# Output projection at the kernel's tail: from four 256-column groups to two 512-column groups, with the w_out tiles repacked on the host to match

A Trainium2 kernel in raw Bass, reviewed for correctness before it was run.

## The reference

~~~python
import jax, jax.numpy as jnp
from jax import lax
import numpy as np
D_MODEL = 1024
BATCH = 1
SEQ = 1024
DEPTH = 1
DEC_BATCH = 8
DEC_SEQ = 4
PAST_LEN = 8192
PAGE_SIZE = 128
N_BRANCH = 4
BRANCH_W = D_MODEL // 2
CONV_A_W = 3
A_GROUPS = 8
RET_HEADS = 4
RET_DK = BRANCH_W // RET_HEADS
RET_DV = BRANCH_W // RET_HEADS
ROPE_BASE = 10000.0
CONV_C_W = 31
C_GROUPS = 8
ML_HEADS = 4
ML_DK = BRANCH_W // ML_HEADS
CHUNK = 128
EPS = 1e-6
N_IN = 16 * BRANCH_W + 2 * ML_HEADS + N_BRANCH * D_MODEL
kernel_name = "hybrid_gated_parallel_conv_retnet_conformer_mlstm_step"
def _split_points():
    W = BRANCH_W
    sizes = [W] * 4 + [W] * 4 + [2 * W, W] + [W] * 5 + [ML_HEADS, ML_HEADS]
    return [int(v) for v in np.cumsum(sizes)]
def rmsnorm(x, g):
    xf = x.astype(jnp.float32)
    y = xf * lax.rsqrt(jnp.mean(xf * xf, axis=-1, keepdims=True) + EPS)
    return (y * g.astype(jnp.float32)).astype(x.dtype)
def layernorm(x, g, b):
    xf = x.astype(jnp.float32)
    mu = jnp.mean(xf, axis=-1, keepdims=True)
    var = jnp.mean(jnp.square(xf - mu), axis=-1, keepdims=True)
    y = (xf - mu) * lax.rsqrt(var + EPS) * g.astype(jnp.float32) + b.astype(jnp.float32)
    return y.astype(x.dtype)
def head_norm(y, g):
    yf = y.astype(jnp.float32)
    mu = jnp.mean(yf, axis=-1, keepdims=True)
    var = jnp.mean(jnp.square(yf - mu), axis=-1, keepdims=True)
    yn = ((yf - mu) * lax.rsqrt(var + EPS)).reshape(*y.shape[:-2], -1)
    return yn * g.astype(jnp.float32)
def causal_dwconv(u, buf, w):
    width = w.shape[0]
    ext = jnp.concatenate([buf.astype(u.dtype), u], axis=1)
    y = lax.conv_general_dilated(ext, w[:, None, :].astype(u.dtype), window_strides=(1,),
                                 padding="VALID", dimension_numbers=("NWC", "WIO", "NWC"),
                                 feature_group_count=u.shape[-1])
    return y, ext[:, ext.shape[1] - (width - 1):]
def rotary(x, pos):
    d = x.shape[-1]
    inv = ROPE_BASE ** (-jnp.arange(0, d, 2, dtype=jnp.float32) / d)
    ang = pos.astype(jnp.float32)[:, None] * inv[None, :]
    cos = jnp.cos(ang)[None, :, None, :]
    sin = jnp.sin(ang)[None, :, None, :]
    xf = x.astype(jnp.float32)
    x1, x2 = xf[..., : d // 2], xf[..., d // 2:]
    return jnp.concatenate([x1 * cos - x2 * sin, x1 * sin + x2 * cos], axis=-1).astype(x.dtype)
def _chunk_len(T):
    return CHUNK if T % CHUNK == 0 else T
def _to_chunks(a, L):
    b, T = a.shape[0], a.shape[1]
    return a.reshape(b, T // L, L, *a.shape[2:]).swapaxes(0, 1).astype(jnp.float32)
def retention_chunked(q, k, v, S0):
    bsz, T, H, _ = q.shape
    L = _chunk_len(T)
    log_g = jnp.log1p(-(2.0 ** (-5.0 - jnp.arange(H, dtype=jnp.float32))))
    idx = jnp.arange(L, dtype=jnp.float32)
    diff = idx[:, None] - idx[None, :]
    decay = jnp.where(diff >= 0, jnp.exp(jnp.maximum(diff, 0.0)[None] * log_g[:, None, None]), 0.0)
    q_dec = jnp.exp((idx[:, None] + 1.0) * log_g[None, :])
    k_dec = jnp.exp((L - 1.0 - idx)[:, None] * log_g[None, :])
    c_dec = jnp.exp(L * log_g)
    def step(S, inp):
        qc, kc, vc = inp
        sc = jnp.einsum('blhd,bshd->bhls', qc, kc) * decay[None]
        intra = jnp.einsum('bhls,bshe->blhe', sc, vc)
        inter = jnp.einsum('blhd,bhde->blhe', qc, S) * q_dec[None, :, :, None]
        S_new = S * c_dec[None, :, None, None] + jnp.einsum('bshd,bshe->bhde', kc * k_dec[None, :, :, None], vc)
        return S_new, intra + inter
    S, out = lax.scan(step, S0.astype(jnp.float32), (_to_chunks(q, L), _to_chunks(k, L), _to_chunks(v, L)))
    return out.swapaxes(0, 1).reshape(bsz, T, H, -1), S
def mlstm_chunked(q, k, v, i_pre, f_pre, C0, n0, m0):
    bsz, T, H, _ = q.shape
    L = _chunk_len(T)
    causal = jnp.tril(jnp.ones((L, L), dtype=bool))
    def step(carry, inp):
        C, n, m = carry
        qc, kc, vc, ic, fc = inp
        F = jnp.cumsum(jax.nn.log_sigmoid(fc), axis=1).transpose(0, 2, 1)
        ig = ic.transpose(0, 2, 1)
        logw = jnp.where(causal, F[..., :, None] - F[..., None, :] + ig[..., None, :], -jnp.inf)
        b = F + m[..., None]
        m_t = jnp.maximum(jnp.max(logw, axis=-1), b)
        wts = jnp.exp(logw - m_t[..., None])
        inter = jnp.exp(b - m_t)
        s = jnp.einsum('blhd,bshd->bhls', qc, kc) * wts
        num = jnp.einsum('bhls,bshe->bhle', s, vc) + jnp.einsum('blhd,bhde->bhle', qc, C) * inter[..., None]
        den = jnp.sum(s, axis=-1) + jnp.einsum('blhd,bhd->bhl', qc, n) * inter
        h = num / jnp.maximum(jnp.abs(den), jnp.exp(-m_t))[..., None]
        F_last = F[..., -1]
        g = F_last[..., None] - F + ig
        m_new = jnp.maximum(F_last + m, jnp.max(g, axis=-1))
        ws = jnp.exp(g - m_new[..., None])
        dec = jnp.exp(F_last + m - m_new)
        C_new = C * dec[..., None, None] + jnp.einsum('bhs,bshd,bshe->bhde', ws, kc, vc)
        n_new = n * dec[..., None] + jnp.einsum('bhs,bshd->bhd', ws, kc)
        return (C_new, n_new, m_new), h.transpose(0, 2, 1, 3)
    carry0 = (C0.astype(jnp.float32), n0.astype(jnp.float32), m0.astype(jnp.float32))
    xs = (_to_chunks(q, L), _to_chunks(k, L), _to_chunks(v, L), _to_chunks(i_pre, L), _to_chunks(f_pre, L))
    (C, n, m), h = lax.scan(step, carry0, xs)
    return h.swapaxes(0, 1).reshape(bsz, T, H, -1), C, n, m
def hybrid_layer(x, pos, buf_a, s_ret, buf_c, c_ml, n_ml, m_ml,
                 norm_g, w_in, conv_a_w, conv_c_w, conv_c_b, ln_c_g, ln_c_b,
                 ret_gn_g, ml_gn_g, ml_gate_b, w_br, w_out):
    bsz, T, _ = x.shape
    dt = x.dtype
    h = rmsnorm(x, norm_g)
    p = jnp.einsum('btd,dn->btn', h, w_in)
    (a_b, a_c, a_u, a_z, r_q, r_k, r_v, r_z, c_glu, c_z,
     m_q, m_k, m_v, m_o, m_z, m_i, m_f, g_all) = jnp.split(p, _split_points(), axis=-1)
    def heads(t, n):
        return t.reshape(bsz, T, n, -1)
    conv_a, new_buf_a = causal_dwconv(a_c * a_u, buf_a, conv_a_w)
    o_a = jax.nn.silu(a_z) * (a_b * conv_a)
    rq = rotary(heads(r_q, RET_HEADS), pos)
    rk = rotary(heads(r_k, RET_HEADS), pos) * (RET_DK ** -0.5)
    ret, new_s_ret = retention_chunked(rq, rk, heads(r_v, RET_HEADS), s_ret)
    o_r = jax.nn.silu(r_z) * head_norm(ret, ret_gn_g).astype(dt)
    glu_v, glu_g = jnp.split(c_glu, 2, axis=-1)
    conv_c, new_buf_c = causal_dwconv(glu_v * jax.nn.sigmoid(glu_g), buf_c, conv_c_w)
    conv_c = conv_c + conv_c_b.astype(dt)
    o_c = jax.nn.silu(c_z) * jax.nn.silu(layernorm(conv_c, ln_c_g, ln_c_b))
    i_pre = m_i + ml_gate_b[:ML_HEADS]
    f_pre = m_f + ml_gate_b[ML_HEADS:]
    hm, new_c, new_n, new_m = mlstm_chunked(heads(m_q, ML_HEADS), heads(m_k, ML_HEADS) * (ML_DK ** -0.5),
                                           heads(m_v, ML_HEADS), i_pre, f_pre, c_ml, n_ml, m_ml)
    hm = jax.nn.sigmoid(heads(m_o, ML_HEADS).astype(jnp.float32)) * hm
    o_m = jax.nn.silu(m_z) * head_norm(hm, ml_gn_g).astype(dt)
    branches = jnp.stack([o_a, o_r, o_c, o_m], axis=2)
    proj = jnp.einsum('btnw,nwd->btnd', branches, w_br)
    gates = jax.nn.sigmoid(g_all.reshape(bsz, T, N_BRANCH, D_MODEL))
    y = jnp.einsum('btd,de->bte', jnp.sum(gates * proj, axis=2), w_out)
    states = (new_buf_a.astype(dt), new_s_ret.astype(dt), new_buf_c.astype(dt),
              new_c.astype(dt), new_n.astype(dt), new_m.astype(dt))
    return x + y, states
def setup_inputs(seed: int = 0) -> dict:
    key = jax.random.key(seed)
    ks = jax.random.split(key, 24)
    W = BRANCH_W
    f32 = jnp.float32
    def nrm(k, shape, s):
        return jax.random.normal(k, shape, f32) * s
    return {
        "x_prompt": nrm(ks[0], (BATCH, SEQ, D_MODEL), 1.0),
        "x_sample": nrm(ks[1], (DEC_BATCH, DEC_SEQ, D_MODEL), 1.0),
        "state_conv_a": nrm(ks[2], (DEPTH, DEC_BATCH, CONV_A_W - 1, W), 1.0),
        "state_ret": nrm(ks[3], (DEPTH, DEC_BATCH, RET_HEADS, RET_DK, RET_DV), 0.1),
        "state_conv_c": nrm(ks[4], (DEPTH, DEC_BATCH, CONV_C_W - 1, W), 1.0),
        "state_mlstm_C": nrm(ks[5], (DEPTH, DEC_BATCH, ML_HEADS, ML_DK, ML_DK), 0.1),
        "state_mlstm_n": nrm(ks[6], (DEPTH, DEC_BATCH, ML_HEADS, ML_DK), 0.1),
        "state_mlstm_m": nrm(ks[7], (DEPTH, DEC_BATCH, ML_HEADS), 1.0),
        "norm_g": 1.0 + nrm(ks[8], (DEPTH, D_MODEL), 0.05),
        "w_in": nrm(ks[9], (DEPTH, D_MODEL, N_IN), D_MODEL ** -0.5),
        "conv_a_w": nrm(ks[10], (DEPTH, CONV_A_W, W), CONV_A_W ** -0.5),
        "conv_c_w": nrm(ks[11], (DEPTH, CONV_C_W, W), CONV_C_W ** -0.5),
        "conv_c_b": nrm(ks[12], (DEPTH, W), 0.02),
        "ln_c_g": 1.0 + nrm(ks[13], (DEPTH, W), 0.05),
        "ln_c_b": nrm(ks[14], (DEPTH, W), 0.02),
        "ret_gn_g": 1.0 + nrm(ks[15], (DEPTH, W), 0.05),
        "ml_gn_g": 1.0 + nrm(ks[16], (DEPTH, W), 0.05),
        "ml_gate_b": jnp.concatenate([nrm(ks[17], (DEPTH, ML_HEADS), 0.1),
                                      jnp.linspace(3.0, 6.0, ML_HEADS, dtype=f32)[None, :]
                                      + nrm(ks[18], (DEPTH, ML_HEADS), 0.1)], axis=-1),
        "w_br": nrm(ks[19], (DEPTH, N_BRANCH, W, D_MODEL), W ** -0.5),
        "w_out": nrm(ks[20], (DEPTH, D_MODEL, D_MODEL), D_MODEL ** -0.5),
        "final_g": 1.0 + nrm(ks[21], (D_MODEL,), 0.05),
    }
def reference(x_prompt, x_sample, state_conv_a, state_ret, state_conv_c, state_mlstm_C,
              state_mlstm_n, state_mlstm_m, norm_g, w_in, conv_a_w, conv_c_w, conv_c_b,
              ln_c_g, ln_c_b, ret_gn_g, ml_gn_g, ml_gate_b, w_br, w_out, final_g):
    W = BRANCH_W
    dt = x_prompt.dtype
    bp, tp = x_prompt.shape[0], x_prompt.shape[1]
    pos_p = jnp.arange(tp, dtype=jnp.int32)
    pos_s = PAST_LEN + jnp.arange(x_sample.shape[1], dtype=jnp.int32)
    z_buf_a = jnp.zeros((bp, CONV_A_W - 1, W), dt)
    z_ret = jnp.zeros((bp, RET_HEADS, RET_DK, RET_DV), jnp.float32)
    z_buf_c = jnp.zeros((bp, CONV_C_W - 1, W), dt)
    z_c = jnp.zeros((bp, ML_HEADS, ML_DK, ML_DK), jnp.float32)
    z_n = jnp.zeros((bp, ML_HEADS, ML_DK), jnp.float32)
    z_m = jnp.zeros((bp, ML_HEADS), jnp.float32)
    hp, hs = x_prompt, x_sample
    new_p = [[] for _ in range(6)]
    new_s = [[] for _ in range(6)]
    for l in range(DEPTH):
        wl = (norm_g[l], w_in[l], conv_a_w[l], conv_c_w[l], conv_c_b[l], ln_c_g[l], ln_c_b[l],
              ret_gn_g[l], ml_gn_g[l], ml_gate_b[l], w_br[l], w_out[l])
        hp, st_p = hybrid_layer(hp, pos_p, z_buf_a, z_ret, z_buf_c, z_c, z_n, z_m, *wl)
        hs, st_s = hybrid_layer(hs, pos_s, state_conv_a[l], state_ret[l], state_conv_c[l],
                                state_mlstm_C[l], state_mlstm_n[l], state_mlstm_m[l], *wl)
        for j in range(6):
            new_p[j].append(st_p[j])
            new_s[j].append(st_s[j])
    y_prompt = rmsnorm(hp, final_g)
    y_sample = rmsnorm(hs, final_g)
    sp = [jnp.stack(a, axis=0) for a in new_p]
    ss = [jnp.stack(a, axis=0) for a in new_s]
    return (y_prompt, y_sample, sp[0], ss[0], sp[1], ss[1], sp[2], ss[2],
            sp[3], ss[3], sp[4], ss[4], sp[5], ss[5])
_drawn_inputs = setup_inputs
def setup_inputs(seed=0):
    import zlib
    import numpy as np
    out = dict(_drawn_inputs(seed))
    spreads = {}
    factors = {'conv_c_b': 8.0, 'ln_c_g': 5.531, 'ln_c_b': 32.543, 'ret_gn_g': 4.073, 'ml_gn_g': 3.991}
    for name, (base, spread) in spreads.items():
        noise = np.random.default_rng([zlib.crc32(name.encode()), seed]).standard_normal(out[name].shape)
        drawn = base * np.exp(spread * noise) if base else spread * noise
        out[name] = __import__('jax').numpy.asarray(drawn.astype(out[name].dtype))
    for name, factor in factors.items():
        out[name] = (out[name] * factor).astype(out[name].dtype)
    return out
~~~

## The kernel before

This version passed the check below.

Parts that the change does not touch are left out, as marked.

~~~python
from contextlib import ExitStack
import concourse.bass as bass
from concourse import mybir
F32 = mybir.dt.float32
F32R = mybir.dt.float32r
ALU = mybir.AluOpType
ACT = mybir.ActivationFunctionType
P = 128
D = 1024
KD = D // P
TP, NB, TS = 1024, 8, 4
NS = NB * TS
T = TP + NS
BLK = T // 3
W = 512
HEADS = 4
CH = TP // P
EPS = 1e-6
KSCALE = float(P) ** -0.5
CW, AW = 31, 3
EXTW = TP + CW - 1 + NB * (TS + CW - 1)
CUEW = TP + AW - 1 + NB * (TS + AW - 1)
RING = 2
BANKS = 6
KP = 3
V_CW, V_AW, V_CB, V_LG, V_LB, V_RG, V_MG = 0, 31, 34, 35, 36, 37, 38
NV = 39
C_ID = 0
C_INT, C_WS, C_INTS, C_WSS, C_DEC, C_DECS, C_BM = 128, 132, 136, 140, 144, 148, 152
C1 = 160
C_TRI, C_MSK, C_TRIS, C_MSKS = 0, 128, 256, 288
C2 = 320
def make_plan():
# ... lines 34 to 36 left out
    def unit(kind, src, *info):
        units.append((kind, info, len(splits)))
        split_of(src, ("ring", len(units) - 1))
    def phase(group, tasks):
        first, at = len(units), 0
# ... lines 42 to 46 left out
        for u, b in blocks:
            for half in range(2):
                plan.append(("blk", u, b, half))
                if b == 2 and half:
                    plan.append(("next",))
                plan.extend(tasks.pop(at, ()))
# ... lines 53 to 60 left out
    def attention(hd):
# ... lines 62 to 65 left out
        return t
    def cols(base, h):
        return ("wa", (base + h * P) // P)
    def mlstm(h):
        return [("mq", cols(5632, h), h), ("mk", cols(6144, h), h), ("mv", cols(6656, h), h), ("mo", cols(7168, h), h)]
    def ret(h):
        return [("rq", cols(2048, h), h + 4), ("rk", cols(2560, h), h + 4), ("rv", cols(3072, h), h + 4)]
    def z(hd):
        return [("z", cols(7680, hd) if hd < 4 else cols(3584, hd - 4), hd)]
    def glu(g):
        return [("cv", cols(4096, g), g), ("cg", cols(4608, g), g)]
    def branch_a(g):
        return [("ac", cols(512, g), g), ("au", cols(1024, g), g), ("ab", cols(0, g), g), ("az", cols(1536, g), g)]
    def project(n, order):
        group = []
# ... lines 81 to 117 left out
    phase(branch_a(3) + project(0, 2), tasks)
    phase([("cz", cols(5120, g), g) for g in range(4)], {})
    body = len(plan)
    phase(project(2, 3), {})
# ... lines 122 to 125 left out
    for s in tail:
        plan.append(s)
        if s == ("next",):
            n += 1
            if 2 <= n and len(extra) < 5:
                extra.append(n)
                plan.append(("extra", len(extra) - 1))
# ... lines 133 to 135 left out
    order = []
    nxt = RING
    for s in plan:
        if s == ("next",):
# ... lines 140 to 142 left out
        if s[0] == "extra":
            order.append(("x", s[1]))
    full = [splits[i] for i in range(RING)]
    where = {i: i for i in range(RING)}
    for o in order:
        if isinstance(o, int):
            where[o] = len(full)
            full.append(splits[o])
        else:
            full.append((("wo", o[1]), ("keep", o[1])))
    for r in range(RING):
        full.append((("wo", 6 + r), ("last", r)))
    full.append((("wo", 5), ("keep", 5)))
    units = [(k, i, where[s]) for k, i, s in units]
    return units, full, plan
UNITS, SPLITS, PLAN = make_plan()
NU, NSPL = len(UNITS), len(SPLITS)
LASTG = max(u for u in range(NU) if UNITS[u][0] == "g")
FREES = {k: "A" for k in ("mq", "mo", "if", "rv", "cv", "cg", "ac", "g")}
# ... lines 162 to 172 left out
FREED = freed_counts()
# ... lines 174 to 181 left out
SGN = running(("z", "az", "cz", "cg"))
CBN = running(("cv", "ac"))
GN = running(("g",))
PN = running(("p",))
def attn(hd, c):
    return hd * (CH + 1) + c
def hybrid_step(nc, xT, xtok, ngain, wa, wg, wi, wb, wo, vec, fg, gbias, c1, c2, decay, rot, ah, chist, m0, st,
                y, sa_p, sa_s, sc_p, sc_s, o_p, o_s, om_p, om_s):
    ctx = ExitStack()
    with ctx:
# ... lines 192 to 202 left out
        def sem(name):
            return ctx.enter_context(nc.semaphore(name))
# ... lines 205 to 210 left out
        o_lo = sb("o_lo", [P, HEADS, T], F32R)
        w_hi = [sb(f"w_hi{i}", [P, D], F32R) for i in range(RING)]
        w_lo = [sb(f"w_lo{i}", [P, D], F32R) for i in range(RING)]
        stage = [sb(f"stage{i}", [P, D]) for i in range(RING)]
        cst = sb("cst", [P, C1])
        vc = sb("vc", [P, HEADS, NV])
# ... lines 217 to 303 left out
        tp = [None, tu, tu, at("tp3", [P, BLK], F32, x_at + 45184)]
        wx_hi = [at(f"wx_hi{i}", [P, D], F32R, x_at + 8192 * i) for i in range(6)]
        wx_lo = [at(f"wx_lo{i}", [P, D], F32R, x_at + 8192 * i + 4096) for i in range(6)]
        spot[0] = o_at
        xr = [sb(f"xr{i}", [P, D]) for i in range(2)]
# ... lines 309 to 314 left out
        bank = [ctx.enter_context(nc.psum_tensor(f"bank{i}", [P, 512], F32)) for i in range(BANKS)]
        tb = ctx.enter_context(nc.psum_tensor("tb", [P, 512], F32))
        pb = ctx.enter_context(nc.psum_tensor("pb", [P, 512], F32))
        ident = cst[:, C_ID:C_ID + P]
        nm_row = nc.dram_tensor("nm_row", [CH * HEADS, P], F32, kind="Internal").ap()
        xt_in = [sem(f"xt_in{i}") for i in range(6)]
        const_in = sem("const_in")
        w_in = [sem(f"w_in{i}") for i in range(RING)]
        hi_done = sem("hi_done")
        lo_done = sem("lo_done")
# ... lines 325 to 389 left out
        fin_lo = sem("fin_lo")
        y_pe = sem("y_pe")
        y_sum = sem("y_sum")
        y_sq = sem("y_sq")
# ... lines 394 to 400 left out
        def tok(b):
            return slice(b * BLK, (b + 1) * BLK)
        def seg(c):
            return slice(c * P, c * P + P) if c < CH else slice(TP, T)
        def ext_parts(e, b, width):
            hist = width - 1
            if b < 2:
                return [(e[:, hist + b * BLK:hist + (b + 1) * BLK], slice(0, BLK), None)]
            tail = e[:, TP + hist:].rearrange("p (n t) -> p n t", n=NB)
            return [(e[:, hist + 2 * BLK:hist + TP], slice(0, BLK - NS), None), (tail[:, :, hist:], slice(BLK - NS, BLK), NB)]
        def cut(ap, s, n):
            return ap[:, s] if n is None else ap[:, s].rearrange("p (n t) -> p n t", n=n)
# ... lines 413 to 417 left out
        def src_of(s):
            kind, i = s
            return {"wa": wa, "wg": wg, "wi": wi, "wb": wb, "wo": wo}[kind][i]
        def dst_of(d, n):
            kind, i = d
            if kind == "keep":
                return wx_hi[i][:, :], wx_lo[i][:, :]
            s = (NU + i) % RING if kind == "last" else i % RING
            return w_hi[s][:, 0:n], w_lo[s][:, 0:n]
        def walk(handlers):
# ... lines 428 to 448 left out
        def _(sp):
            def tile(n):
                ap = src_of(SPLITS[n][0])
                sp.dma_start(stage[n % RING][:, 0:ap.shape[-1]], ap).then_inc(w_in[n % RING], 16)
            for i in range(6):
                b, k0 = i // 2, 4 * (i % 2)
# ... lines 455 to 464 left out
            for n in range(2, NSPL):
                sp.wait_ge(lo_done, n - RING + 1)
                tile(n)
                if n == 2:
                    sp.wait_ge(hn_dve, 3)
                    sp.wait_ge(hn_pool, 3)
                    sp.dma_start(cst2[:, :], c2).then_inc(late_in, 16)
            sp.wait_ge(blk_done, 3 * NU)
            sp.wait_ge(olo_done, 16)
            sp.dma_start(fgb[:, :], fg.partition_broadcast(P)).then_inc(late_in, 16)
# ... lines 475 to 480 left out
        def _(pe):
# ... lines 482 to 484 left out
            def mean(b):
                if b == 0:
                    for i in range(2):
                        keep_busy((12, 5)[i])
                        pe.wait_ge(half_sum, i + 1)
                        mm = pe.matmul(tb[:, 0:BLK], ones[:, :], sq[0][:, 4 * i, :], start=(i == 0), stop=(i == 1))
                    mm.then_inc(ss_done, 1)
                    return
                for k in range(KD):
                    if k % 4 == 0:
                        pe.wait_ge(sq_done, 2 * b + k // 4 + 1)
                    mm = pe.matmul((pb if b == 1 else bank[5])[:, 0:BLK], ones[:, :],
                                   sq[b % 2][:, k, :], start=(k == 0), stop=(k == KD - 1))
                mm.then_inc(ss_done, 1)
            pe.wait_ge(ones_set, 1)
            mean(0)
# ... lines 501 to 503 left out
            def blk(u, b, half):
# ... lines 505 to 513 left out
                if u == 0:
                    pe.wait_ge(hl_dve, b + 1)
                    pe.wait_ge(hl_pool, b + 1)
                if kind == "p" and b == 0 and info[1] == 0:
                    pe.wait_ge(olo_done, 4 * info[0] + 4)
                if n >= BANKS:
# ... lines 520 to 522 left out
            def blk_half(u, b, half):
# ... lines 524 to 526 left out
                for k in range(nk // 2 * half, nk // 2 * (half + 1)):
                    hi = w_hi[u % RING][:, k * P:(k + 1) * P]
                    lo = w_lo[u % RING][:, k * P:(k + 1) * P]
                    out = bank[n % BANKS][:, 0:BLK]
                    pe.matmul(out, hi, a_hi[:, k, tok(b)], start=(k == 0), stop=False)
                    pe.matmul(out, hi, a_lo[:, k, tok(b)], start=False, stop=False)
                    mm = pe.matmul(out, lo, a_hi[:, k, tok(b)], start=False, stop=(k == nk - 1))
                if half:
                    mm.then_inc(blk_done, 1)
            def m1():
                pe.wait_ge(gate_act, 1)
                for c in range(CH + 1):
                    r = P if c < CH else NS
                    mm = pe.transpose(tb[0:r, 8 * c:8 * c + 8], gif[0:8, seg(c)], ident[0:8, 0:8])
                mm.then_inc(gate_pe, 1)
            def m3():
                pe.wait_ge(gate_dve, 3)
# ... lines 544 to 556 left out
            def m6():
# ... lines 558 to 561 left out
                for h in range(HEADS):
                    mm = pe.matmul(tb[:, 192 + 8 * h:200 + 8 * h], ident[0:4, h:h + 1].to_broadcast([4, P]), dms[:, :],
                                   start=True, stop=True)
                mm.then_inc(gate_pe, 1)
            def m7():
                pe.wait_ge(gate_dve, 7)
                pe.transpose(pb[:, 0:32], nm[:, :], ident[0:32, 0:32])
                for i in range(3):
                    mm = pe.transpose(pb[0:NS, 32 + 4 * i:36 + 4 * i], rs[:, i, :], ident[0:4, 0:4])
                mm.then_inc(gate_pe, 1)
            def mws():
                pe.wait_ge(gate_dve, 8)
                for h in range(HEADS):
                    mm = pe.matmul(pb[0:NS, h * NS:(h + 1) * NS], ident[0:4, h:h + 1].to_broadcast([4, NS]), rs[:, 0, :],
                                   start=True, stop=True)
                mm.then_inc(gate_pe, 1)
            def tiles(hd):
                q = qkv[hd % 2]
# ... lines 580 to 587 left out
                        pe.wait_ge(gate_dve, 17)
                    else:
                        pe.wait_ge(pt_used, 3 * hd)
                else:
                    pe.wait_ge(kv_ready, attn(hd, c))
                    pe.wait_ge(sw_ready, attn(hd, c))
                pe.transpose(tb[0:r, 0:P], k[:, s], ident)
                pe.transpose(tb[0:r, P:2 * P], v[:, s], ident)
                if hd < 4:
                    pe.transpose(tb[0:r, 2 * P:3 * P], o[:, s], ident)
                pe.matmul(tb[0:r, 3 * P:3 * P + r], k[:, s], q[:, s], start=True, stop=True).then_inc(tb_ready, 1)
            def b(hd, c):
                q, _, _, _ = tiles(hd)
                e, n = width(hd), attn(hd, c)
                pe.wait_ge(kv_ready, n + 1)
                pe.wait_ge(sw_ready, n + 1)
                if n:
                    pe.wait_ge(num_done, n)
                if c == 0:
                    pe.wait_ge(cn_final, 2 * hd + 1)
                    if hd:
                        pe.wait_ge(pt_used, 3 * hd)
                pe.matmul(pb[:, 0:e], sw[:, :], v1[:, 0:e], start=True, stop=True)
                if c:
                    pe.matmul(pb[:, P + 1:P + 1 + e], q[:, seg(c)], cn[hd % 2][:, 0:e], start=True, stop=True)
                pe.matmul(pb[:, 258:258 + e], kw[:, :], v1[:, 0:e], start=True,
                          stop=True).then_inc(pb_ready, 1)
            def as_(hd):
                a(hd, CH)
            def bs1(hd):
                e, n = width(hd), attn(hd, CH)
                pe.wait_ge(kv_ready, n + 1)
                pe.wait_ge(sw_ready, n + 1)
                pe.wait_ge(num_done, n)
                pe.wait_ge(smp_in, 16 * (hd + 1))
                pe.matmul(pb[0:NS, 0:e], sw[:, 0:NS], v1s[:, 0:e], start=True, stop=True)
                for i in range(NB):
                    pe.matmul(pb[0:NS, P + 1:P + 1 + e], qm[:, NS * i:NS * i + NS], smp[:, i, 0:e], start=(i == 0), stop=(i == NB - 1))
                pe.wait_ge(kx_ready, hd + 1)
                state_half(hd, 0)
            def state_half(hd, half):
                e = width(hd)
                for i in range(4):
                    out = tb[:, 129 * i:129 * i + e] if i < 3 else pb[:, 258:258 + e]
                    mm = pe.matmul(out, kx[:, 4 * half + i, :], v1s[:, 0:e], start=True, stop=True)
                mm.then_inc(upd_ready, 1)
            def bs2(hd):
                pe.wait_ge(upd_done, 2 * hd + 1)
                state_half(hd, 1)
            def pt(hd, half):
                pe.wait_ge(norm_done, hd + 1)
                if half == 0:
                    pe.wait_ge(upd_done, 2 * hd + 2)
                    for g, t in ((0, tb), (1, pb)):
                        for c in range(4):
                            mm = pe.transpose(t[:, c * P:(c + 1) * P], rt[:, 4 * g + c, 0:P], ident)
                        mm.then_inc(pt_ready, 1)
                else:
                    pe.wait_ge(pt_used, 3 * hd + 1)
                    pe.transpose(tb[:, 0:NS], rt[0:NS, CH, 0:P], ident[0:NS, 0:NS]).then_inc(pt_ready, 1)
            def ln1(b):
                pe.wait_ge(pt_used, 24)
                pe.wait_ge(ln_dve, 4 * b + 1)
                pe.matmul(tb[:, 0:BLK], ones[:, :], lnsq[:, 0, :], start=True, stop=True).then_inc(ln_pe, 1)
            def ln2(b):
                pe.wait_ge(ln_dve, 4 * b + 3)
                pe.matmul(pb[:, 0:BLK], ones[:, :], lnsq[:, 0, :], start=True, stop=True).then_inc(ln_pe, 1)
            walk({"blk": blk, "m1": m1, "m3": m3, "m4": m4, "m5": m5, "m6": m6, "m7": m7, "mws": mws,
                  "a": a, "b": b, "as": as_, "bs1": bs1, "bs2": bs2, "pt": pt, "ln1": ln1, "ln2": ln2})
            ring = bank + [tb, pb]
            pe.wait_ge(lo_done, NSPL - 3)
            for i in range(9):
                s = seg(i) if i < 8 else slice(T - P, T)
                pe.wait_ge(fin_lo, i + 3)
                if i < 3:
                    for n in range(3 * NU - BANKS, 3 * NU):
                        if n % BANKS // 2 == i:
                            pe.wait_ge(freed[FREED[n][0]], FREED[n][1])
                if i >= 4:
                    pe.wait_ge(y_sum, 2 * (i - 3))
                for q in range(4):
                    out = ring[2 * (i % 4) + q // 2][:, 256 * (q % 2):256 * (q % 2) + 256]
                    for k in range(KD):
                        if i == 0 and q == 2 and k == 4:
                            pe.wait_ge(lo_done, NSPL)
                        cols = slice(256 * (k % 4), 256 * (k % 4) + 256)
                        if q < 3:
                            hi, lo = wx_hi[2 * q + k // 4][:, cols], wx_lo[2 * q + k // 4][:, cols]
                        else:
                            slot = (NU + k // 4) % RING
                            hi, lo = w_hi[slot][:, cols], w_lo[slot][:, cols]
                        pe.matmul(out, h_hi[:, k, s], hi, start=(k == 0), stop=False)
                        pe.matmul(out, h_hi[:, k, s], lo, start=False, stop=False)
                        mm = pe.matmul(out, h_lo[:, k, s], hi, start=False, stop=(k == KD - 1))
                    if q % 2:
                        mm.then_inc(y_pe, 1)
        @block.scalar
        def _(act):
            own = Chain(act, act_step)
            nxt = [0]
            def split_hi(n):
                src, dst = SPLITS[n]
                size = src_of(src).shape[-1]
                act.wait_ge(w_in[n % RING], 16 * (n // RING + 1))
                if dst[0] == "ring" and dst[1] >= RING:
                    act.wait_ge(blk_done, place(dst[1] - RING, 2) + 1)
                if dst[0] == "last":
                    act.wait_ge(blk_done, place(NU + dst[1] - RING, 2) + 1)
                if dst == ("keep", 0):
                    act.wait_ge(olo_done, 16)
                    for s in ext_out:
                        act.wait_ge(s, 64)
                    act.wait_ge(misc_out, 64)
                if dst == ("keep", 5):
                    act.wait_ge(acc_final, 1)
                act.activation(dst_of(dst, size)[0], stage[n % RING][:, 0:size], ACT.Copy).then_inc(hi_done, 1)
            def next_():
                if nxt[0] < NSPL:
                    split_hi(nxt[0])
                    nxt[0] += 1
            def square(i):
                b, k0 = i // 2, 4 * (i % 2)
                act.wait_ge(xt_in[i], 16)
                if b == 2:
                    act.wait_ge(ss_done, 1)
                act.activation(sq[b % 2][:, k0:k0 + 4, :], xt[:, b, k0:k0 + 4, :], ACT.Square).then_inc(sq_done, 1)
            def root(b):
                act.wait_ge(ss_done, b + 1)
                act.activation(rstd_b[:, tok(b)], (tb, pb, bank[5])[b][:, 0:BLK], ACT.Sqrt, scale=0.5,
                               bias=eps[:, :]).then_inc(sqrt_done, 1)
            def upper(b):
                for ready, ks in ((hn_pool, slice(0, KP)), (hn_dve, slice(KP, KD))):
                    act.wait_ge(ready, b + 1)
                    act.activation(h_hi[:, ks, tok(b)], xt[:, b, ks, :], ACT.Copy).then_inc(hh_done, 1)
            def gain(b):
                act.wait_ge(sq_done, 2 * b + 1)
                for k in range(KP):
                    mul = act.activation(xt[:, b, k, :], xt[:, b, k, :], ACT.Copy, scale=ng[:, k:k + 1])
                mul.then_inc(hg_act, 1)
            act.wait_ge(ones_set, 2)
            own(act.activation(ss[:, 0, 1:2], eps[:, :], ACT.Sqrt))
            square(0)
            square(1)
            act.wait_ge(ng_in, 16)
            gain(0)
            next_()
            root(0)
            square(2)
            square(3)
            gain(1)
            upper(0)
            root(1)
            next_()
            square(4)
            square(5)
            gain(2)
            upper(1)
            root(2)
            upper(2)
            def sigmoid_to_sg(u, b, src):
                n = SGN[(u, b)]
                if n >= 2:
                    act.wait_ge(sg_used, n - 1)
                act.activation(sg[n % 2][:, :], src, ACT.Sigmoid).then_inc(sg_ready, 1)
            def blk(u, b):
                kind, info, _ = UNITS[u]
                n = place(u, b)
                ps = bank[n % BANKS][:, 0:BLK]
                if kind in ("mk", "mv", "rq", "rk", "au", "ab", "p"):
                    return
                act.wait_ge(blk_done, n + 1)
                if kind == "if":
                    if b == 0:
                        act.wait_ge(const_in, 64)
                    act.activation(gif[0:8, tok(b)], ps[0:8, :], ACT.Identity, bias=gb[:, :]).then_inc(freed["A"], 1)
                elif kind in ("mq", "mo", "rv"):
                    hd = info[0]
                    dst = {"mq": qkv[hd % 2][:, 0], "mo": ob[hd % 2][:, :], "rv": qkv[hd % 2][:, 2]}[kind]
                    act.activation(dst[:, tok(b)], ps, ACT.Copy).then_inc(freed["A"], 1)
                    if kind in ("mo", "rv") and b == 2:
                        act.wait_ge(freed["A"], FREED[n][1])
                        act.sem_inc(qkv_act, 1)
                elif kind in ("z", "az", "cz"):
                    if kind == "z" and b == 0 and 3 <= info[0] < 7:
                        act.wait_ge(qkv_dve, info[0] + 2)
                    sigmoid_to_sg(u, b, ps)
# ... lines 774 to 782 left out
                elif kind == "g":
                    m = GN[(u, b)]
                    if m >= 3:
                        act.wait_ge(gs_used, m - 2)
                    if info[1] == 0 and info[0] >= 2:
                        act.wait_ge(olo_done, 4 * info[0] + 4)
                    act.activation(gs[info[0]][:, tok(b)], ps, ACT.Sigmoid).then_inc(freed["A"], 1)
# ... lines 790 to 807 left out
            def a(hd, c):
# ... lines 809 to 819 left out
                if hd < 4:
                    if c == 0 and hd:
                        act.wait_ge(norm_done, hd)
                    own(act.activation(so[0:r, c, :], tb[0:r, 2 * P:3 * P], ACT.Sigmoid))
# ... lines 824 to 879 left out
            def blk_and_out(u, b, half):
# ... lines 881 to 883 left out
                kind, info, _ = UNITS[u]
                if b == 2 and kind in ("az", "cz"):
                    g = info[0]
                    split_out((8 if kind == "az" else 12) + g, ta if kind == "az" else cc[g], g)
            def fin_first(part):
                act.wait_ge(blk_done, place(LASTG, 2) + 1)
                act.wait_ge(acc_done, 21 + part)
                for i in range(2):
                    ks = slice(7 * part, 7 + part)
                    act.activation(h_hi[:, ks, seg(i)], acc[:, ks, seg(i)], ACT.Copy).then_inc(fin_hi, 1)
            walk({"fin": fin_first, "blk": blk_and_out, "next": next_, "extra": lambda i: next_(), "m1": m1, "m2": m2, "m7": m7, "mw": mw,
# ... lines 895 to 917 left out
        def _(pool):
            nxt = [0]
            def split_lo(n):
                src, dst = SPLITS[n]
                size = src_of(src).shape[-1]
                hi, lo = dst_of(dst, size)
                pool.wait_ge(hi_done, n + 1)
                pool.tensor_tensor(lo, stage[n % RING][:, 0:size], hi.bitcast(F32), ALU.subtract).then_inc(lo_done, 1)
            def next_():
                if nxt[0] < NSPL:
# ... lines 928 to 967 left out
            def blk(u, b, half):
# ... lines 969 to 971 left out
                g = info[0] if info else 0
                if kind == "z" and b == 0 and g == 2:
                    pool.wait_ge(gate_act, 13)
                    pool.dma_start(tab[:, :], rot).then_inc(tab_in, 16)
                if kind == "cg" and b == 2:
                    if g == 0:
                        pool.dma_start(ext[0][:, TP + CW - 1:].rearrange("p (n t) -> p n t", n=NB)[:, :, 0:CW - 1],
# ... lines 979 to 983 left out
                    pool.dma_start(sc_s[:, g], e[:, TP + CW - 1:].rearrange("p (n t) -> p n t", n=NB)[:, :, TS:]).then_inc(ext_out[g % 2], 16)
                if kind == "cv" and b == 0 and g >= 1:
                    if g == 1:
                        pool.dma_start(ahist[:, :, :, :], ah).then_inc(ahist_in, 16)
# ... lines 988 to 991 left out
                    pool.dma_start(ext[g % 2][:, TP + CW - 1:].rearrange("p (n t) -> p n t", n=NB)[:, :, 0:CW - 1],
                                   chist[:, g]).then_inc(hist_in, 16)
                if b == 2 and kind in ("az", "cz"):
                    split_out((8 if kind == "az" else 12) + g, ta if kind == "az" else cc[g], g)
                    if kind == "az" and g == 3:
                        pool.wait_ge(cao_done, 4)
                        pool.dma_start(sa_p, cao[:, :, 0:2]).then_inc(misc_out, 16)
# ... lines 999 to 1018 left out
        def _(dve):
            own = Chain(dve, dve_step)
            TT = dve.tensor_tensor
# ... lines 1022 to 1080 left out
            def blk(u, b, half):
# ... lines 1082 to 1099 left out
                elif kind in ("rq", "rk"):
# ... lines 1101 to 1103 left out
                    rotate(ps, qkv[hd % 2][:, 0 if kind == "rq" else 1, tok(b)], b, n)
                    if kind == "rk" and b == 2:
                        dve.sem_inc(qkv_dve, 1)
                elif kind == "z":
                    hd, m = info[0], SGN[(u, b)]
                    dve.wait_ge(sg_ready, m + 1)
                    if b == 0 and hd:
                        dve.wait_ge(olo_done, hd)
                    TT(zs[:, tok(b)], ps, sg[m % 2][:, :], ALU.mult).then_inc(sg_used, 1)
# ... lines 1113 to 1254 left out
            def m5():
# ... lines 1256 to 1258 left out
                for c in range(CH):
                    s = slice(4 * c, 4 * c + 4)
                    own(TT(mrow[:, 36 + 4 * c:40 + 4 * c], mrow[:, s], row[:, s], ALU.max))
                    own.wait()
# ... lines 1263 to 1274 left out
            def m7():
# ... lines 1276 to 1279 left out
                own.wait()
                a32 = slice(0, 32)
                s4 = slice(32, 36)
                own(TT(ex[:, 0, a32], nmt[:, a32], mb[:, 0:32], ALU.add))
                own(TT(ex[:, 1, :], nmt[:, :], ff[:, :], ALU.subtract))
# ... lines 1285 to 1407 left out
            def pt(hd, half):
                gain = vc[:, hd % 4, (V_MG if hd < 4 else V_RG):(V_MG if hd < 4 else V_RG) + 1]
                parts = [(tb, slice(0, 512)), (pb, slice(512, 1024))] if half == 0 else [(tb, slice(TP, T))]
                for i, (t, s) in enumerate(parts):
                    dve.wait_ge(pt_ready, 3 * hd + 1 + i + 2 * half)
# ... lines 1413 to 1466 left out
            def fin_first(part):
                for i in range(2):
                    ks = slice(7 * part, 7 + part)
                    dve.wait_ge(fin_hi, 2 * part + i + 1)
                    TT(h_lo[:, ks, seg(i)], acc[:, ks, seg(i)], h_hi[:, ks, seg(i)].bitcast(F32), ALU.subtract).then_inc(fin_lo, 1)
            walk({"fin": fin_first, "blk": blk, "m1": m1, "m2": m2, "m3": m3, "m4": m4, "m5": m5, "m6": m6, "m7": m7, "mw": mw, "mws": mws,
                  "a": a, "b": b, "as": as_, "bs1": bs1, "bs2": bs2, "pn": pn, "pr": pr, "pt": pt, "tap": tap,
                  "ln0": ln0, "ln1": ln1, "ln2": ln2, "ln3": ln3})
            own.wait()
            dve.sem_inc(acc_final, 1)
            def fin(i):
                s = seg(i)
                dve.wait_ge(fin_hi, i + 3)
                TT(h_lo[:, :, s], acc[:, :, s], h_hi[:, :, s].bitcast(F32), ALU.subtract).then_inc(fin_lo, 1)
            dve.wait_ge(late_in, 32)
            for i in range(9):
                if i + 2 < 9:
                    fin(i + 2)
                dve.wait_ge(xr_in[i % 2], 16 * (i // 2 + 1))
                if i >= 2:
                    dve.wait_ge(y_sq, i - 1)
                for q in range(2):
                    dve.wait_ge(y_pe, 2 * i + q + 1)
                    s = slice(512 * q, 512 * q + 512)
                    TT(yt[i % 2][:, s], (bank + [tb, pb])[2 * (i % 4) + q][:, :], xr[i % 2][:, s], ALU.add).then_inc(y_sum, 1)
                dve.wait_ge(y_act, i + 1)
                dve.reciprocal(ss[:, i, 1:2], ss[:, i, 1:2]).then_inc(y_rec, 1)
                dve.wait_ge(y_rec, i + 1)
                if i >= 2:
                    dve.wait_ge(y_out[i % 2], 16 * (i // 2))
                dve.scalar_tensor_tensor(yo[i % 2][:, :], yt[i % 2][:, :], ss[:, i, 1:2], fgb[:, :], ALU.mult,
                                         ALU.mult).then_inc(y_done, 1)
def _constants(np):
    f = np.float32
    log_g = np.log1p(-(2.0 ** (-5.0 - np.arange(HEADS))))
    t = np.arange(P)
    ts = np.arange(NS) % TS
    seq = np.arange(NS) // TS
    c1 = np.zeros((P, C1), f)
    c1[:, C_ID:C_ID + P] = np.eye(P)
    c1[:, C_INT:C_INT + 4] = np.exp((t[:, None] + 1.0) * log_g)
    c1[:, C_WS:C_WS + 4] = np.exp((P - 1.0 - t)[:, None] * log_g) * KSCALE
    c1[:NS, C_INTS:C_INTS + 4] = np.exp((ts[:, None] + 1.0) * log_g)
    c1[:NS, C_WSS:C_WSS + 4] = np.exp((TS - 1.0 - ts)[:, None] * log_g) * KSCALE
    c1[:, C_DEC:C_DEC + 4] = np.exp(P * log_g)
    c1[:, C_DECS:C_DECS + 4] = np.exp(TS * log_g)
    c1[:NS, C_BM:C_BM + NB] = seq[:, None] == np.arange(NB)
    causal = t[:, None] <= t[None, :]
    causal_s = (seq[:, None] == seq[None, :]) & (ts[:, None] <= ts[None, :])
    c2 = np.zeros((P, C2), f)
    c2[:, C_TRI:C_TRI + P] = causal
    c2[:, C_MSK:C_MSK + P] = np.where(causal, 3e38, -1e30)
    c2[:NS, C_TRIS:C_TRIS + NS] = causal_s
    c2[:NS, C_MSKS:C_MSKS + NS] = np.where(causal_s, 3e38, -1e30)
    decay = np.zeros((HEADS, P, P + NS), f)
    for h in range(HEADS):
        decay[h, :, :P] = np.where(causal, np.exp(np.maximum(t[None, :] - t[:, None], 0) * log_g[h]), 0) * KSCALE
        decay[h, :NS, P:] = np.where(causal_s, np.exp(np.maximum(ts[None, :] - ts[:, None], 0) * log_g[h]), 0) * KSCALE
    pos = np.concatenate([np.arange(TP), 8192 + ts]).astype(f)
    inv = f(10000.0) ** (-np.arange(0, P, 2, dtype=f) / f(P))
    ang = (inv.astype(f)[:, None] * pos[None, :]).astype(f).astype(np.float64)
    rot = np.concatenate([np.cos(ang), np.sin(ang)], 0).astype(f)
    return {"c1": c1, "c2": c2, "decay": decay, "rot": rot}
def kernel(x_prompt, x_sample, state_conv_a, state_ret, state_conv_c, state_mlstm_C, state_mlstm_n, state_mlstm_m,
           norm_g, w_in, conv_a_w, conv_c_w, conv_c_b, ln_c_g, ln_c_b, ret_gn_g, ml_gn_g, ml_gate_b, w_br, w_out,
           final_g):
    import numpy as np
    import concourse.bacc as bacc
    from concourse.bass_utils import run_bass_kernel_spmd
    def arr(x):
        return np.asarray(x)
    def feat(x):
        x = np.moveaxis(x, -1, 0)
        return np.moveaxis(x.reshape(HEADS, P, *x.shape[1:]), 0, 1)
    x = np.concatenate([arr(x_prompt)[0], arr(x_sample).reshape(NS, D)])
    w = arr(w_in)[0]
    def tiles(m, c):
        k, n = m.shape
        return m.reshape(k // P, P, n // c, c).transpose(2, 1, 0, 3).reshape(n // c, P, k // P * c)
    vec = np.concatenate([arr(conv_c_w)[0], arr(conv_a_w)[0], arr(conv_c_b), arr(ln_c_g), arr(ln_c_b), arr(ret_gn_g),
                          arr(ml_gn_g)])
    states = np.zeros((8, P, NB, P + 1), np.float32)
    states[0:4, :, :, 0:P] = arr(state_mlstm_C)[0].transpose(1, 2, 0, 3)
    states[0:4, :, :, P] = arr(state_mlstm_n)[0].transpose(1, 2, 0)
    states[4:8, :, :, 0:P] = arr(state_ret)[0].transpose(1, 2, 0, 3)
    wo = arr(w_out)[0].reshape(2, 4, P, 4, 256).transpose(3, 0, 2, 1, 4).reshape(8, P, D)
    ins = {
        "xT": x.T.reshape(KD, P, 3, BLK).transpose(2, 1, 0, 3), "xtok": x, "ngain": arr(norm_g)[0].reshape(KD, P).T,
        "wa": tiles(w[:, 0:8192], P), "wg": tiles(w[:, 8200:], P), "wi": tiles(w[:, 8192:8320], P),
        "wb": np.concatenate([tiles(arr(w_br)[0, n], P) for n in range(4)]), "wo": wo, "vec": feat(vec),
        "fg": arr(final_g), "gbias": arr(ml_gate_b).T,
    }
    k = _constants(np)
    ins |= {"c1": k["c1"], "c2": k["c2"], "decay": k["decay"], "rot": k["rot"]}
    ins |= {"ah": feat(arr(state_conv_a)[0]), "chist": feat(arr(state_conv_c)[0]), "m0": arr(state_mlstm_m)[0].T,
            "st": states}
    outs = {"y": (T, D), "sa_p": (P, HEADS, 2), "sa_s": (P, HEADS, 16), "sc_p": (P, HEADS, CW - 1),
            "sc_s": (P, HEADS, NB, CW - 1), "o_p": (8, P, P + 1), "o_s": (8, P, NB, P + 1), "om_p": (1, HEADS),
            "om_s": (HEADS, NB)}
    nc = bacc.Bacc("TRN2", target_bir_lowering=False, num_devices=1)
    arrays, args = {}, {}
    for name, a in ins.items():
        a = np.ascontiguousarray(a)
        arrays[f"in_{name}"] = a
        args[name] = nc.dram_tensor(f"in_{name}", a.shape, F32, kind="ExternalInput").ap()
    for name, shape in outs.items():
        args[name] = nc.dram_tensor(f"out_{name}", shape, F32, kind="ExternalOutput").ap()
    hybrid_step(nc, **args)
    r = run_bass_kernel_spmd(nc, [arrays], core_ids=[0]).results[0]
    o = {name: r[f"out_{name}"] for name in outs}
    def back(a, *shape):
        a = a.reshape(P, HEADS, *shape)
        return np.ascontiguousarray(a.transpose(2, 3, 1, 0).reshape(1, shape[0], shape[1], W))
    os_ = o["o_s"].transpose(2, 0, 1, 3)
    c = np.ascontiguousarray
    return (c(o["y"][:TP]).reshape(1, TP, D), c(o["y"][TP:]).reshape(NB, TS, D),
            back(o["sa_p"], 1, 2), back(o["sa_s"], NB, 2),
            c(o["o_p"][4:, :, :P])[None, None], c(os_[:, 4:, :, :P])[None],
            back(o["sc_p"], 1, CW - 1), back(o["sc_s"], NB, CW - 1),
            c(o["o_p"][:4, :, :P])[None, None], c(os_[:, :4, :, :P])[None],
            c(o["o_p"][:4, :, P])[None, None], c(os_[:, :4, :, P])[None],
            o["om_p"].reshape(1, 1, HEADS), c(o["om_s"].T).reshape(1, NB, HEADS))
~~~

## The change

The last matmul stage multiplies the gated sum by `w_out` in two passes of 512 output columns per token segment instead of four passes of 256. Each accumulation group then fills one whole PSUM bank, and the stage issues half as many matmuls for the same arithmetic. The host lays `w_out` out as eight tiles, each holding two contraction blocks of 512 columns, so the six resident tiles and the two ring slots keep their sizes and their load order.

~~~diff
--- before.py
+++ after.py
@@ -664,24 +664,23 @@
                         if n % BANKS // 2 == i:
                             pe.wait_ge(freed[FREED[n][0]], FREED[n][1])
                 if i >= 4:
                     pe.wait_ge(y_sum, 2 * (i - 3))
-                for q in range(4):
-                    out = ring[2 * (i % 4) + q // 2][:, 256 * (q % 2):256 * (q % 2) + 256]
+                for q in range(2):
+                    out = ring[2 * (i % 4) + q][:, :]
                     for k in range(KD):
-                        if i == 0 and q == 2 and k == 4:
+                        if i == 0 and q == 1 and k == 4:
                             pe.wait_ge(lo_done, NSPL)
-                        cols = slice(256 * (k % 4), 256 * (k % 4) + 256)
-                        if q < 3:
-                            hi, lo = wx_hi[2 * q + k // 4][:, cols], wx_lo[2 * q + k // 4][:, cols]
+                        t, cols = 4 * q + k // 2, slice(512 * (k % 2), 512 * (k % 2) + 512)
+                        if t < 6:
+                            hi, lo = wx_hi[t][:, cols], wx_lo[t][:, cols]
                         else:
-                            slot = (NU + k // 4) % RING
+                            slot = (NU + t) % RING
                             hi, lo = w_hi[slot][:, cols], w_lo[slot][:, cols]
                         pe.matmul(out, h_hi[:, k, s], hi, start=(k == 0), stop=False)
                         pe.matmul(out, h_hi[:, k, s], lo, start=False, stop=False)
                         mm = pe.matmul(out, h_lo[:, k, s], hi, start=False, stop=(k == KD - 1))
-                    if q % 2:
-                        mm.then_inc(y_pe, 1)
+                    mm.then_inc(y_pe, 1)
         @block.scalar
         def _(act):
             own = Chain(act, act_step)
             nxt = [0]
@@ -1548,9 +1547,9 @@
     states = np.zeros((8, P, NB, P + 1), np.float32)
     states[0:4, :, :, 0:P] = arr(state_mlstm_C)[0].transpose(1, 2, 0, 3)
     states[0:4, :, :, P] = arr(state_mlstm_n)[0].transpose(1, 2, 0)
     states[4:8, :, :, 0:P] = arr(state_ret)[0].transpose(1, 2, 0, 3)
-    wo = arr(w_out)[0].reshape(2, 4, P, 4, 256).transpose(3, 0, 2, 1, 4).reshape(8, P, D)
+    wo = arr(w_out)[0].reshape(4, 2, P, 2, 512).transpose(3, 0, 2, 1, 4).reshape(8, P, D)
     ins = {
         "xT": x.T.reshape(KD, P, 3, BLK).transpose(2, 1, 0, 3), "xtok": x, "ngain": arr(norm_g)[0].reshape(KD, P).T,
         "wa": tiles(w[:, 0:8192], P), "wg": tiles(w[:, 8200:], P), "wi": tiles(w[:, 8192:8320], P),
         "wb": np.concatenate([tiles(arr(w_br)[0, n], P) for n in range(4)]), "wo": wo, "vec": feat(vec),
~~~

## The check

The check is the build for the chip, then a run in the instruction-level simulator with its race detector on. The run must end, and the outputs must be finite and agree with the reference within bounds. The ways it can end:

A. it passes
B. a data race: two accesses to the same memory (SBUF, PSUM or DRAM) that nothing orders, a PSUM bank conflict among them
C. a semaphore race: a wait that different increments can meet, or an increment or clear that is not ordered with a wait and can change what the wait sees
D. deadlock or hang: instructions wait on each other for ever, whether the build finds the cycle, the simulator stops, or the run times out
E. NaN or inf turns up in an output or on the way
F. wrong values: finite, but they differ from the reference by more than the check allows
G. a read of memory that was never written or still holds another tile's data, or an access out of bounds
H. the build refuses the kernel: no space, an operand or instruction that the hardware rules do not allow, or a check of the builder such as low-precision accumulation
I. the chip stops the program with an error

## The review, before the run

**Host layout against device indices (safe).** `reshape(4, 2, P, 2, 512).transpose(3, 0, 2, 1, 4)` puts column half q and contraction block k in tile `4*q + k//2`, at columns `512*(k%2)`. The device uses the same expression for `t` and `cols`. Each tile is still [128, 1024], so DMA and split sizes do not change.

**Ring slots (safe).** Tiles 6 and 7 go to `(NU + i) % RING` with i = 0, 1. The kernel now reads `(NU + t) % RING` with t = 6, 7. RING is 2, so the parity is the same.

**PSUM (safe).** Each output is [128, 512] fp32, which is exactly one 2 KiB bank. The Trainium skill's TensorE page allows 512 moving columns. Each bank now holds one accumulation group instead of two consecutive ones. Segment 0 uses banks 0 and 1, which the `n % BANKS // 2 == i` wait frees. Reuse from i = 4 is held by `y_sum` at `2 * (i - 3)`.

**`y_pe` (safe).** The old code incremented on q = 1 and q = 3. The new code increments on q = 0 and q = 1, which is again two per segment. DVE's wait for `2 * i + q + 1` still means bank q is complete.

**Weight tiles against `lo_done` (doubtful).** `make_plan` ends the split list with wo 6, wo 7 and wo 5, in that order. They are splits NSPL-3, NSPL-2 and NSPL-1. `pe.wait_ge(lo_done, NSPL - 3)` therefore covers only wo 0 to 4. Everything later depends on `pe.wait_ge(lo_done, NSPL)`.

In the old loop that wait stood at q = 2, k = 4. The tile index there was 2*2 + 1 = 5, the first read of wo 5. The new wait stands at q = 1, k = 4. The tiles for segment 0, q = 1 are:
- k = 0, 1: t = 4, covered by NSPL-3.
- k = 2, 3: t = 5, before the full wait.
- k = 4, 5: t = 6, after the wait.
- k = 6, 7: t = 7, after the wait.

Six matmuls in segment 0 therefore read `wx_hi[5]` and `wx_lo[5]` with only NSPL-3 guaranteed. ACT writes `wx_hi[5]` in `split_hi` and Pool writes `wx_lo[5]` in `split_lo`.

**Can another edge order them?**
- `fin_lo >= 3` is met by the first increment of DVE's `fin_first(1)`, inside `walk`.
- The wo 5 split on ACT waits for `acc_final`, which DVE raises only after `walk` returns. The `fin_lo` edge is thus earlier than the write.
- The `freed` waits concern block evacuations inside the walk, also earlier.
- Segment 0 has no `y_sum` wait.
- PE program order adds nothing, since the full wait comes after these reads.

No visible edge puts either write before those reads. Some ACT lines after the walk are not shown, but the `acc_final` wait fixes the earliest place of this split.

**Timing.** In streamed columns the first wo 5 read is where it was: 60×256 = 30×512. A schedule might land the tile in time, but that is not an ordering. A race detector should object whatever the values. If PE runs early, it multiplies by old contents of the reused x region.

**Numerics (safe apart from that).** The three products hi·hi, hi·lo and lo·hi, and the order over k, are unchanged.

**Least trust:** `if i == 0 and q == 1 and k == 4`. The first read of tile 5 is at k = 2.

A 4%, B 88%, C 1%, D 1%, E 1%, F 3%, G 1%, H 1%, I 0%
Forecast: B

## The result

The version failed with a data race.

~~~text
RaceCondition: Single-core race (core 0)
READ(wx_hi5_148) without proper synchronization with prior op WRITE(wx_hi5_148) which is Activation instruction #693, but this READ is only synchronized with Activation instructions through #691.
Prior Instruction I-12735 : ACT Activation wait:S[acc_final]>=1 out=[dt.float32r@wx_hi5_148_set:[[1024, 128], [1, 1024]]] in=[dt.float32@stage0_58_set:[[1024, 128], [1, 1024]], 0, 1, 0] func=ActivationFunctionType.Copy  update:S[hi_done]++1
Current Instruction I-10367 :  PE Matmult out=[dt.float32@bank1_set:[[512, 128], [1, 512]]] in=[dt.float32r@wx_hi5_148_set:[[1024, 128], [1, 512]], dt.float32r@h_hi_49_set+2112:[[8448, 128], [1, 128]]] start_tensor_calc=False stop_tensor_calc=False tile_size=(128, 128) tile_position=(0, 0) 
  Fi
~~~

## The repair

A later version passed the same check. Against the failing version:

~~~diff
--- before.py
+++ after.py
@@ -662,19 +662,19 @@
                 if i < 3:
                     for n in range(3 * NU - BANKS, 3 * NU):
                         if n % BANKS // 2 == i:
                             pe.wait_ge(freed[FREED[n][0]], FREED[n][1])
                 if i >= 4:
                     pe.wait_ge(y_sum, 2 * (i - 3))
                 for q in range(2):
                     out = ring[2 * (i % 4) + q][:, :]
                     for k in range(KD):
-                        if i == 0 and q == 1 and k == 4:
+                        if i == 0 and q == 1 and k == 2:
                             pe.wait_ge(lo_done, NSPL)
                         t, cols = 4 * q + k // 2, slice(512 * (k % 2), 512 * (k % 2) + 512)
                         if t < 6:
                             hi, lo = wx_hi[t][:, cols], wx_lo[t][:, cols]
                         else:
                             slot = (NU + t) % RING
                             hi, lo = w_hi[slot][:, cols], w_lo[slot][:, cols]
                         pe.matmul(out, h_hi[:, k, s], hi, start=(k == 0), stop=False)
                         pe.matmul(out, h_hi[:, k, s], lo, start=False, stop=False)
~~~

## Why

**What the tool names.** The operands place the read exactly.
- `h_hi` is 8448 elements per partition, which is 8 × 1056, so `h_hi_49_set+2112` is contraction block k = 2 (2 × 1056) at token 0, segment i = 0.
- The output fills `bank1` from column 0. With i = 0, `ring[2 * (i % 4) + q]` gives q = 1.
- The weight operand is the first 512 columns of `wx_hi5`. This agrees with `t, cols = 4 * q + k // 2, slice(512 * (k % 2), 512 * (k % 2) + 512)`, which gives t = 5 and columns 0 to 511.

Of the three matmuls at k = 2, only the first pairs `h_hi` with `hi`. It is the first read of tile 5 anywhere in the stage.

**Why nothing orders it.** The split list ends with wo 6, wo 7, wo 5. `pe.wait_ge(lo_done, NSPL - 3)` therefore covers every split except those three. Tile 5 becomes safe only at `pe.wait_ge(lo_done, NSPL)`.

Before the change, that wait stood at q = 2, k = 4, where the tile index `2 * q + k // 4` first reaches 5. With two 512-column groups, tile 5 is first used at q = 1, k = 2, and k = 4 is the first use of tile 6. The failing version set its wait at `if i == 0 and q == 1 and k == 4`. The trips k = 2 and k = 3, six matmuls, ran ahead of it.

**Order on the other side.** The tool shows the write waiting on `acc_final`. DVE raises that only after `walk` returns. PE's wait on `fin_lo` for segment 0 asks for 3, which the first increment of `fin_first(1)` meets inside the walk. That edge comes before the write and cannot cover it.

The numbers fit. PE is ordered after ACT through #691 and the write is #693. `fin_first(1)`'s two activations and then the wo 7 split come before the wo 5 split: the `fin_lo` edge reaches the first of those activations, and the `freed` wait for the last unit's b = 1 block, which DVE raises after `fin_first(1)`, reaches the second, #691.

**The repair.** One line changes: `k == 4` becomes `k == 2`. Before that point, q = 1 reads only tile 4 (k = 0, 1), which the NSPL-3 wait covers. After it, all eight tiles are complete:
- Pool increments `lo_done` once per split, in order.
- Before each subtraction Pool waits for `hi_done`, so `lo_done` at NSPL covers ACT's copy into `wx_hi[5]` as well as Pool's write of `wx_lo[5]`.
- Segments 1 to 8 follow in PE program order.

This cures the fault, because a real semaphore edge now precedes the first use. It also puts the wait back where it stood in streamed columns: 60 matmuls of 256 before the change, 30 of 512 now. The failing version waited after 36 of 512.

The rest of the change needed no repair, though its new tile order is what moved the first use of tile 5 ahead of k = 4. The host `reshape` and `transpose`, the `(NU + t) % RING` slots, the 512-column banks and the unconditional `y_pe` increment are identical in the version that passed.

**What is not settled.** The message is cut off and reports one race. The `wx_lo[5]` reads at the same two trips lack an edge by the same reasoning, but no run shown flags them. No run shows whether the values would have been wrong in the failing version.

## On a chip

It could do harm: if PE reached q = 1, k = 2 of segment 0 before ACT and Pool had both written tile 5, the projection for tokens 0 to 127, columns 512 to 1023, would be computed from earlier bytes, with no error raised by this code. The final RMS norm, taken over the whole row, would carry the error into the other columns of `y` for those tokens. The Trainium skill's architecture overview states that the engines run independently and that unsynchronised access to the same memory is a real hazard. Whether the timing would lose that race on a chip is not shown.

## The review in hindsight

The review was right, in letter and in place. The deciding step was listing the tile index for each k of the new loop's q = 1 group against the two `lo_done` thresholds: "k = 2, 3: t = 5, before the full wait." It then tried the other edges PE holds at that point. It showed that `fin_lo` at 3 is raised inside the walk, while the wo 5 split cannot start until `acc_final`, after it. It also said that the equal streamed-column count concerns timing and gives no ordering. The tool's operand offsets (k = 2, `bank1`, `wx_hi5`) match that forecast.

## What to carry to other kernels

When a loop is regrouped, a wait guarded by literal loop indices has to be derived again from the first trip that touches the protected buffer. Tabulate the buffer index for each trip, before and after, against what each semaphore threshold covers. Here the earlier threshold does not cover tiles 5, 6 and 7, so the first use of any of them, tile 5 at q = 1, k = 2, fixes the latest place of the wait. For any remaining edge, check that its increment is ordered after the completion of the write in question and is not merely late in the kernel.
